# A change to a kernel

A Trainium2 kernel in raw Bass. Each change is traced through the code before it is run; then its result is given, and at the end why.

## The inputs

From the reference program:

~~~python
D_MODEL = 1024
BATCH = 1
SEQ = 128
DEPTH = 1
DEC_BATCH = 1
DEC_SEQ = 1024
PAST_LEN = 256
GRID_W = 64
W_A = 256
W_B = 256
W_C = 512
HEAD_C = 64
H_C = W_C // HEAD_C
D_MIX = W_A + W_B + W_C
CONV_A = 3
CONV_B = 31
LORA_W = 64
LORA_A = 64
N_DIR = 2
OFF_B = 4 * W_A
OFF_C = OFF_B + 3 * W_B
SHIFT_W = 3 * W_C + N_DIR * LORA_W + N_DIR * LORA_A
OFF_G = OFF_C + SHIFT_W
D_IN = OFF_G + W_C
RMS_EPS = 1e-6
LN_EPS = 1e-5
GN_EPS = 64e-5
kernel_name = "hybrid_conv_rwkv7_flow_step"
_drawn_inputs = setup_inputs
def setup_inputs(seed: int = 0) -> dict:
    key = jax.random.key(seed)
    ks = jax.random.split(key, 32)
    nrm = lambda i, shape, s: jax.random.normal(ks[i], shape, jnp.float32) * s
    L = DEPTH
    return {
        'x_prompt': nrm(0, (BATCH, SEQ, D_MODEL), 1.0),
        'x_sample': nrm(1, (DEC_BATCH, DEC_SEQ, D_MODEL), 1.0),
        'c': nrm(2, (DEC_BATCH, D_MODEL), 1.0),
        'state_rwkv': nrm(3, (DEC_BATCH, DEPTH, N_DIR, H_C, HEAD_C, HEAD_C), 0.3),
        'c_ctx': nrm(4, (D_MODEL,), 1.0),
        'ada_w': nrm(5, (L, D_MODEL, 3 * D_MODEL), 0.5 * D_MODEL ** -0.5),
        'ada_b': nrm(6, (L, 3 * D_MODEL), 0.02),
        'g_pre': 1.0 + nrm(7, (L, D_MODEL), 0.05),
        'g_post': 1.0 + nrm(8, (L, D_MODEL), 0.05),
        'w_in': nrm(9, (L, D_MODEL, D_IN), D_MODEL ** -0.5),
        'conv_a': nrm(10, (L, CONV_A, W_A), CONV_A ** -0.5),
        'conv_b': nrm(11, (L, CONV_B, W_B), CONV_B ** -0.5),
        'conv_b_bias': nrm(12, (L, W_B), 0.02),
        'ln_b_g': 1.0 + nrm(13, (L, W_B), 0.05),
        'ln_b_b': nrm(14, (L, W_B), 0.02),
        'mu': jax.random.uniform(ks[15], (L, SHIFT_W), jnp.float32, 0.1, 0.9),
        'w0': jax.random.uniform(ks[16], (L, N_DIR, W_C), jnp.float32, -4.0, 1.0),
        'w2': nrm(17, (L, N_DIR, LORA_W, W_C), 0.1 * LORA_W ** -0.5),
        'a0': nrm(18, (L, N_DIR, W_C), 0.5),
        'a2': nrm(19, (L, N_DIR, LORA_A, W_C), 0.1 * LORA_A ** -0.5),
        'k_k': 0.85 + nrm(20, (L, W_C), 0.05),
        'k_a': 1.0 + nrm(21, (L, W_C), 0.05),
        'r_k': nrm(22, (L, H_C, HEAD_C), 0.1),
        'gn_g': 1.0 + nrm(23, (L, W_C), 0.05),
        'gn_b': nrm(24, (L, W_C), 0.02),
        'w_out': nrm(25, (L, D_MIX, D_MODEL), D_MIX ** -0.5),
    }
def setup_inputs(seed=0):
    import zlib
    import numpy as np
    out = dict(_drawn_inputs(seed))
    spreads = {}
    factors = {'state_rwkv': 7.734,
     'g_post': 3.986,
     'conv_b_bias': 8.0,
     'ln_b_g': 8.0,
     'ln_b_b': 49.869,
     'w2': 4.072,
     'gn_g': 5.306,
     'gn_b': 24.182}
    for name, (base, spread) in spreads.items():
        noise = np.random.default_rng([zlib.crc32(name.encode()), seed]).standard_normal(out[name].shape)
        drawn = base * np.exp(spread * noise) if base else spread * noise
        out[name] = __import__('jax').numpy.asarray(drawn.astype(out[name].dtype))
    for name, factor in factors.items():
        out[name] = (out[name] * factor).astype(out[name].dtype)
    return out
~~~

## The kernel

This version passes the check below. Parts that the changes do not touch are left out, as marked.

~~~python
from contextlib import ExitStack
import concourse.bass as bass
from concourse import mybir
ALU = mybir.AluOpType
ACT = mybir.ActivationFunctionType
F32 = mybir.dt.float32
F32R = mybir.dt.float32r
P = 128
D_MODEL = 1024
KT = D_MODEL // P
SEQ, DEC_SEQ = 128, 1024
GRID_W = 64
ROWS = DEC_SEQ // GRID_W
TP, TS = 2, 132
W = TS + DEC_SEQ + 2
NB = 3
NC = W // NB
D_MIX = 1024
CONV_A, CONV_B = 3, 31
HEAD = 64
C = 64
PAIRS = 4
LEVELS = 6
E_HALF = 0.6065306597126334
RMS_EPS, LN_EPS, GN_EPS, KK_EPS = 1e-6, 1e-5, 64e-5, 1e-12
VEC_ROWS = {}
# ... lines 27 to 33 stand in the diff
N_CB = 2 * CONV_B
N_C = VEC_ROWS["c_ctx"][1] + VEC_ROWS["c"][1]
PIECES = [("gc", 14), ("gc", 15), ("u2", 5), ("u1", 4), ("gb", 6), ("xa", 0), ("cg", 2), ("bg", 1), ("ga", 3),
          ("mix", 7), ("mix", 8), ("mix", 9), ("mix", 10), ("mix", 11), ("mix", 12), ("mix", 13)]
TILES = [kind for kind, _ in PIECES for _ in range(2)]
MIX0 = TILES.index("mix")
MIXES = TILES.count("mix")
RING = 3
PIECE = 2048
N_ADA = KT
GATE_AFTER = 1
GATES = KT // 2
LOADS = [("ada", k) for k in range(KT)]
for _n in range(len(PIECES)):
    LOADS.append(("z", _n))
    if 0 <= _n - GATE_AFTER < GATES:
        LOADS.append(("gate", _n - GATE_AFTER))
HT_BANKS = [(k, TP, P, 0, 0) for k in range(KT)] + \
           [(k, TS + 512 * g, 512, 1 + 4 * g, 1) for g in range(2) for k in range(KT)]
# ... lines 53 to 55 left out
def hybrid_step_kernel(nc, x_prompt, x_sample, c, state_rwkv, c_ctx, ada_w, ada_b, g_pre, g_post, w_in,
                       conv_a, conv_b, conv_b_bias, ln_b_g, ln_b_b, mu, w0, w2, a0, a2, k_k, k_a,
                       r_k, gn_g, gn_b, w_out, y_prompt, y_sample, new_state):
    ctx = ExitStack()
    with ctx:
        def sb(name, *shape):
            return ctx.enter_context(nc.sbuf_tensor(name, [P, *shape], F32))
# ... lines 63 to 69 left out
        def rounded(name, at, *shape):
            return nc.alloc_sbuf_tensor_at(name, [P, *shape], F32R, offset=at)[:, :, :]
        def sem(name):
            return ctx.enter_context(nc.semaphore(name))
        ps = ctx.enter_context(nc.psum_tensor("ps", [P, 8, 512], F32))
        gate_dram = nc.dram_tensor("gate_scratch", [2, D_MODEL], F32, kind="Internal").ap()
        mix_dram = nc.dram_tensor("mix_scratch", [8, P, W], F32, kind="Internal").ap()
        hT = sb("hT", KT, W)
        hT_at = place(hT)
        y = hT[:, 0:4, :]
        q = hT[:, 4:8, :]
        zc = sb("zc", 18, W)
        zc_at = place(zc)
        vT, kT, rT, kkT = (zc[:, 4 * n:4 * n + 4, :] for n in range(4))
        lwT, laT = zc[:, 16, :], zc[:, 17, :]
        zflat = zc[:, :, :].rearrange("p a w -> p (a w)")
        xtok = zflat[:, 0:9 * D_MODEL].rearrange("p (i d) -> p i d", i=9)
        ARENA = 20240
        arena = sb("arena", ARENA)
        arena_at = place(arena)
        vec = sb("vec", N_VEC)
        cb = sb("cb", N_CB)
        cah = sb("cah", 6)
        smod = sb("smod", 16)
        hmu = sb("hmu", 14)
# ... lines 95 to 100 stand in the diff
        eye = sb("eye", P)
        eyes = sb("eyes", C)
        hka = sb("hka", PAIRS)
        oka = sb("oka", PAIRS)
        heads = sb("heads", P)
        tri = sb("tri", 2, 3, C)
        w2s = sb("w2s", 512)
        a2s = sb("a2s", 512)
        def carve(start=0):
            at = [start]
            def take(*shape):
                n = 1
                for s in shape:
                    n *= s
                v = arena[:, at[0]:at[0] + n]
                at[0] += n
                assert at[0] <= ARENA, at[0]
# ... lines 118 to 123 left out
        def cols(name):
            return vec[:, VEC_ROWS[name][0]:VEC_ROWS[name][0] + VEC_ROWS[name][1]]
        def col(name, i):
            return cols(name)[:, i:i + 1]
# ... lines 128 to 130 left out
        ring = take(RING, PIECE)
        take(2, PIECE)
        lo2 = take(4, W)
        raw = take(2, W)
        nsum = take(W)
        ones = take(P)
        back = take(4, P)
        kn = take(W)
        w_rest = rounded("weights_rest", arena_at, RING, PIECE)
        w_round = rounded("weights_rounded", arena_at + 4 * RING * PIECE, 2, PIECE)
        lo2_r = rounded("input_rest_2", arena_at + 4 * (RING + 2) * PIECE, 4, W)
        kk_r = rounded("input_rest_1", zc_at + 4 * 12 * W, 4, W)
        hi_of_h = rounded("input_rounded", hT_at, KT, W)
        lo_full = [kkT[:, k, :] if k < 4 else lo2[:, k - 4, :] for k in range(KT)]
        lo_of_h = [kk_r[:, k, :] if k < 4 else lo2_r[:, k - 4, :] for k in range(KT)]
        T = zc[:, 0:8, :]
# ... lines 147 to 155 stand in the diff
        part1 = ExitStack()
        def sem1(name):
            s = part1.enter_context(nc.semaphore(name))
            sems1.append(s.num)
            return s
        sems1 = []
# ... lines 162 to 168 stand in the diff
        s_wo1 = sem1("weights_rest_ready")
# ... lines 170 to 177 stand in the diff
        s_c = sem1("modulation_landed")
        s_ct = sem1("modulation_transposed")
        s_vt = sem1("vectors_transposed")
# ... lines 181 to 188 stand in the diff
        s_sd = sem1("x_deviation_ready")
        s_xn = sem1("x_normalised")
        s_xt = sem1("x_transposed")
        s_ha = sem1("hT_written_by_act")
        s_z = sem1("tile_projected")
        s_th = sem1("tanh_ready")
        s_glu = sem1("glu_ready")
        s_gb = sem1("gate_b_ready")
        s_xa = sem1("xa_copied")
        s_cx = sem1("cg_times_xa_ready")
        s_bg = sem1("bg_applied")
        s_ya = sem1("ya_ready")
        s_raw = sem1("raw_copied")
        s_sum = sem1("neighbours_summed")
        s_mix = sem1("shift_mixed")
# ... lines 204 to 223 left out
        def dest(m):
            return zc[:, m + 8 if m < 4 else m if m < 8 else m - 8 if m < 12 else m + 4, :]
        def zbanks(j):
            return ps[:, NB * (j % 2):NB * (j % 2) + NB, 0:NC]
        def as3(a):
            return a.rearrange("p (n w) -> p n w", n=NB)
        def read_by(j):
            i = j - TILES.index(TILES[j])
            if TILES[j] == "u2":
                i += TILES.count("gc")
            return {"u2": s_th, "u1": s_glu, "gb": s_gb, "xa": s_xa, "cg": s_cx, "bg": s_bg, "ga": s_ya,
                    "mix": s_raw, "gc": s_gc}[TILES[j]], i + 1
        with nc.Block() as block:
            @block.sync
            def _(sp):
                def flat(a):
                    names = "abcd"[:len(a.shape)]
                    return a if len(names) == 1 else a.rearrange(f"{' '.join(names)} -> ({' '.join(names)})")
                def load_ada(k):
# ... lines 243 to 249 stand in the diff
                    if name == "c":
                        for k in range(RING):
                            load_ada(k)
                sp.dma_start(vb[0:N_CB, :], conv_b.rearrange("a j (h p) -> (a j h) p", p=P)).then_inc(s_vec, 16)
                def spill(first, tiles, ready, count, spilled):
                    sp.wait_ge(ready, count)
                    sp.dma_start(mix_dram[first:first + 2].rearrange("m p w -> p m w"), tiles).then_inc(spilled, 16)
                for n, (kind, k) in enumerate(LOADS):
                    if n >= RING:
                        before, m = LOADS[n - RING]
                        used, per = {"ada": (s_wu, 1), "gate": (s_gu, 1), "z": (s_z, 2)}[before]
                        sp.wait_ge(used, per * (m + 1))
                    slot = ring[:, n % RING, :]
                    if kind == "ada":
                        if k >= RING:
                            load_ada(k)
                    elif kind == "gate":
                        sp.dma_start(slot.rearrange("p (k n) -> p k n", k=2),
                                     ada_w[0, 2 * k * P:2 * (k + 1) * P, 2048:3072].rearrange("(k p) n -> p k n", p=P)).then_inc(s_wl[n % RING], 16)
                    else:
# ... lines 270 to 283 stand in the diff
                        spill(6, T[:, 6:8, :], s_gc, 4, s_sg)
                    if (kind, k) == ("z", MIX0 // 2 + RING):
# ... lines 286 to 292 stand in the diff
            @block.gpsimd
            def _(pool):
                n_pool = [0]
                def link(ins):
                    n_pool[0] += 1
                    ins.then_inc(s_pool, 1)
                    pool.wait_ge(s_pool, n_pool[0])
                link(pool.memset(blocks, 1.0))
                for l in range(7):
                    b = 1 << l
                    m = blocks[:, l, :].rearrange("p (n b) -> p n b", b=b)
                    link(pool.affine_select(out=m, in_=m, compare_op=ALU.is_ge, fill=0.0, base=0,
                                            pattern=[[-b, P // b], [0, b]], channel_multiplier=1))
                    link(pool.affine_select(out=m, in_=m, compare_op=ALU.is_ge, fill=0.0, base=b - 1,
                                            pattern=[[b, P // b], [0, b]], channel_multiplier=-1))
                    if l == 0:
                        pool.tensor_copy(eye[:, :], blocks[:, 0, :]).then_inc(s_const, 1)
                link(pool.tensor_copy(heads[:, :], blocks[:, 6, :]))
                for half in range(2):
                    r = slice(64 * half, 64 * half + 64)
                    link(pool.tensor_copy(eyes[r, :], blocks[r, 0, r]))
                    link(pool.tensor_tensor(lvl[r, :, :], blocks[r, 1:7, r], blocks[r, 0:6, r], ALU.subtract))
                pool.memset(ones[:, :], 1.0 / 256)
                link(pool.memset(triw, 1.0))
                for n, (sign, base) in enumerate(((1, -1), (1, 0), (-1, -1), (-1, 0))):
                    link(pool.affine_select(out=triw[:, n, :], in_=triw[:, n, :], compare_op=ALU.is_ge, fill=0.0,
                                            base=base, pattern=[[sign, P]], channel_multiplier=-sign))
                for d in range(2):
                    for half in range(2):
                        r = slice(64 * half, 64 * half + 64)
                        for slot, kind in enumerate((0, 1, 0)):
                            link(pool.tensor_copy(tri[r, d, slot, :], triw[r, 2 * d + kind, r]))
                for n, e in enumerate((RMS_EPS, LN_EPS, KK_EPS, GN_EPS)):
                    pool.memset(epst[:, n:n + 1], e)
                link(pool.memset(back, 0.0))
                link(pool.affine_select(out=back, in_=back, compare_op=ALU.not_equal, fill=1.0, base=0,
                                        pattern=[[-32, 4], [-16, 2], [0, HEAD]], channel_multiplier=1))
                link(pool.memset(kn[:, 0:16], 0.0))
                for a in (0, TS - 2, W - 2):
                    for v, n in ((hi_of_h, KT), (kk_r, 4), (lo2_r, 4)):
                        last = pool.tensor_copy(v[:, :, a:a + 2], kn[:, 0:2 * n].rearrange("p (k c) -> p k c", c=2))
                last.then_inc(s_const, 1)
                def split_rest(p):
                    slot = ring[:, LOADS.index(("z", p)) % RING, :]
                    pool.wait_ge(s_wh, p + 1)
                    pool.tensor_tensor(w_rest[:, LOADS.index(("z", p)) % RING, :], slot,
                                       w_round[:, p % 2, :].bitcast(F32), ALU.subtract).then_inc(s_wo1, 1)
                for n, (k, at, w, _, s) in enumerate(HT_BANKS):
                    if n == KT + 2:
# ... lines 342 to 345 left out
                    pool.tensor_tensor(lo_of_h[k][:, at:at + w], lo_full[k][:, at:at + w], hi_of_h[:, k, at:at + w].bitcast(F32),
                                       ALU.subtract).then_inc(s_hs[0], 1)
                for j in range(len(TILES)):
# ... lines 349 to 351 left out
                    if m >= 0:
# ... lines 353 to 355 left out
                        pool.tensor_tensor(nsum[:, 1:W - 1], raw[:, m % 2, 0:W - 2], raw[:, m % 2, 2:W], ALU.add).then_inc(s_sum, 1)
            @block.scalar
            def _(act):
# ... lines 359 to 375 left out
                def round_weights(p):
                    n = LOADS.index(("z", p))
                    act.wait_ge(s_wl[n % RING], 16 * (n // RING + 1))
                    if p >= 2:
                        act.wait_ge(s_z, 2 * (p - 1))
                    act.activation(w_round[:, p % 2, :], ring[:, n % RING, :], ACT.Copy).then_inc(s_wh, 1)
                for n in range(len(HT_BANKS)):
                    if n == KT:
                        round_weights(0)
                    k, at, w, _, s = HT_BANKS[n]
                    act.wait_ge(s_xt, n + 1)
                    act.activation(hi_of_h[:, k, at:at + w], ps[:, n % 8, 0:w], ACT.Identity,
                                   bias=shf[:, k, s:s + 1], scale=scl[:, k, s:s + 1]).then_inc(s_ha, 1)
                def kk_norm(a):
# ... lines 390 to 393 left out
                    act.activation(zc[:, 17, :], kT[:, a, :], ACT.Square, scale=col("k_k", a)).then_inc(s_kq, 1)
# ... lines 395 to 438 left out
                    if h and (j + 3) // 2 < len(PIECES):
                        round_weights((j + 3) // 2)
                    if j == MIX0 - 1:
                        layer_norm()
                    if MIX0 + 5 <= j <= MIX0 + 8:
                        kk_norm(j - MIX0 - 5)
                    if j == MIX0 + 13:
                        act.wait_ge(s_mix, 13)
                        act.activation(lwT, lwT, ACT.Tanh).then_inc(s_lwt, 1)
            @block.tensor
            def _(pe):
                pe.wait_ge(s_const, 1)
                pe.wait_ge(s_c, 32)
                pe.transpose(ps[:, 5, 0:N_C], va[0:N_C, :], eye[0:N_C, 0:N_C]).then_inc(s_ct, 1)
                pe.wait_ge(s_smod, 1)
# ... lines 454 to 470 stand in the diff
                        pe.wait_ge(s_sc, 1)
                    if n >= 8:
                        pe.wait_ge(s_hf, n - 7)
                    for i in range(w // P):
                        last = pe.transpose(ps[:, n % 8, P * i:P * i + P], xtok[:, i0 + i, P * k:P * k + P], eye[:, :])
                    last.then_inc(s_xt, 1)
                def layer_norm(step):
                    if step < NB:
                        n = step
                        cut = slice(n * NC, (n + 1) * NC)
                        if n == 0:
                            pe.wait_ge(s_cv, 2)
                        else:
                            pe.wait_ge(s_lx, n)
                        pe.matmul(ps[:, 6, 0:NC], ones[:, :], T[:, 4, cut], start=True, stop=False)
# ... lines 486 to 494 left out
                def kk_norm(a):
                    pe.wait_ge(s_kq, a + 1)
                    for n in range(NB):
# ... lines 498 to 501 left out
                        pe.matmul(ps[32 * a:32 * a + 32, 6 + n % 2, 0:NC], heads[:, 48:80], zc[:, 17, n * NC:(n + 1) * NC],
# ... lines 503 to 505 left out
                for j in range(len(TILES)):
                    p = j // 2
                    cut = slice(P * (j % 2), P * (j % 2) + P)
                    w_hi = w_round[:, p % 2, :].rearrange("p (k n) -> p k n", k=KT)
                    w_lo = w_rest[:, LOADS.index(("z", p)) % RING, :].rearrange("p (k n) -> p k n", k=KT)
# ... lines 511 to 515 left out
                    for b in range(NB):
                        o, cols_b = ps[:, NB * (j % 2) + b, 0:NC], slice(NC * b, NC * (b + 1))
                        if j == 0 and b < 2:
                            pe.wait_ge(s_hf, (2 * KT + 1, len(HT_BANKS))[b])
                            for by in range(2):
                                pe.wait_ge(s_hs[by], rests(by, (2 * KT, len(HT_BANKS))[b]))
                        for k in range(KT):
                            pe.matmul(o, w_hi[:, k, cut], hi_of_h[:, k, cols_b], start=(k == 0), stop=False)
                            pe.matmul(o, w_hi[:, k, cut], lo_of_h[k][:, cols_b], start=False, stop=False)
                            last = pe.matmul(o, w_lo[:, k, cut], hi_of_h[:, k, cols_b], start=False, stop=(k == KT - 1))
                        if b == NB - 1:
                            last.then_inc(s_z, 1)
                        if j == MIX0 or (j == MIX0 + 1 and b == 0):
                            layer_norm(NB * (j - MIX0) + b)
                        if MIX0 + 6 <= j <= MIX0 + 9 and b == 0:
                            kk_norm(j - MIX0 - 6)
                    g = p - GATE_AFTER
                    if j % 2 and 0 <= g < GATES:
# ... lines 534 to 543 stand in the diff
                    for n in range(NB):
                        at = NB * a + n
                        if at >= 2:
                            pe.wait_ge(s_kn, at - 1)
                        pe.matmul(ps[:, 6 + at % 2, 0:NC], back[:, a, :], kn[:, n * NC:(n + 1) * NC],
                                  start=True, stop=True).then_inc(s_kp, 1)
            @block.vector
            def _(dve):
                n_dve = [0]
                def link(ins):
                    n_dve[0] += 1
                    ins.then_inc(s_dve, 1)
                    dve.wait_ge(s_dve, n_dve[0])
                dve.wait_ge(s_ct, 1)
                dve.tensor_copy(vec[:, 0:N_C], ps[:, 5, 0:N_C]).then_inc(s_vc, 1)
                dve.wait_ge(s_vc, 1)
                dve.wait_ge(s_tm, 1)
                link(dve.scalar_tensor_tensor(out=smod[:, :], in0=small[:, 18:34], scalar=1.0, in1=vec[:, 0:16],
                                              op0=ALU.add, op1=ALU.mult))
                dve.tensor_scalar(smod[:, :], smod[:, :], 0.5, None, ALU.mult).then_inc(s_smod, 1)
                dve.wait_ge(s_ss, 9)
                dve.tensor_scalar(ss, ss, 1.0 / D_MODEL, RMS_EPS, ALU.mult, ALU.add).then_inc(s_ms, 1)
                dve.wait_ge(s_sd, 1)
                link(dve.reciprocal(rs, ss))
                for i in range(9):
                    dve.tensor_scalar(xtok[:, i, :], xtok[:, i, :], rs[:, i:i + 1], None, ALU.mult).then_inc(s_xn, 1)
                dve.wait_ge(s_vt, 1)
                dve.tensor_copy(vec[:, N_C:], ps[:, 6, N_C:N_VEC]).then_inc(s_vc, 1)
                dve.wait_ge(s_vt, 2)
                dve.tensor_scalar(cb[:, :], ps[:, 7, 0:N_CB], 0.5, None, ALU.mult)
                dve.wait_ge(s_vc, 2)
                dve.tensor_scalar(cah[:, :], cols("conv_a"), 0.5, None, ALU.mult)
                dve.tensor_scalar(hmu[:, :], cols("mu"), 0.5, None, ALU.mult)
                dve.tensor_scalar(hka[:, :], cols("k_a"), 0.5, None, ALU.mult)
# ... lines 578 to 589 stand in the diff
                for n in range(len(HT_BANKS)):
                    k, at, w, _, s = HT_BANKS[n]
                    dve.wait_ge(s_ha, n + 1)
                    dve.tensor_scalar(lo_full[k][:, at:at + w], ps[:, n % 8, 0:w], scl[:, k, s:s + 1], shf[:, k, s:s + 1],
                                      ALU.mult, ALU.add).then_inc(s_hf, 1)
                    if REST_BY[n] == 1:
                        dve.wait_ge(s_hf, n + 1)
                        dve.tensor_tensor(lo_of_h[k][:, at:at + w], lo_full[k][:, at:at + w], hi_of_h[:, k, at:at + w].bitcast(F32),
                                          ALU.subtract).then_inc(s_hs[1], 1)
                U1 = TILES.index("u1")
                taps_after = dict(zip(range(U1, MIX0), (5, 6, 6, 6, 7, 7, 3, 3, 6, 6, 4, 3)))
                assert sum(taps_after.values()) == 2 * CONV_B
                taps_done = [0]
                def conv_some(n):
                    for _ in range(n):
                        g, tap = divmod(taps_done[0], CONV_B)
# ... lines 606 to 610 left out
                def conv_taps(g, first, last):
                    x, o = T[:, 2 + g, :], T[:, 4 + g, :]
                    order = [CONV_B // 2] + [t for t in range(CONV_B) if t != CONV_B // 2]
                    for t in order[first:last]:
                        w = cb[:, 2 * t + g:2 * t + g + 1]
                        off = t - CONV_B // 2
                        if off == 0:
                            link(dve.tensor_scalar(o, x, w, col("conv_b_bias", g), ALU.mult, ALU.add))
                            continue
                        for at, n, step in ((TP, SEQ, 1), (TS, ROWS, GRID_W)):
# ... lines 621 to 623 left out
                            a, b = at + lo * step, at + hi * step
                            done = dve.scalar_tensor_tensor(out=o[:, a:b], in0=x[:, a + off * step:b + off * step], scalar=w,
                                                            in1=o[:, a:b], op0=ALU.mult, op1=ALU.add)
                        if t == order[-1]:
                            done.then_inc(s_cv, 1)
                        else:
                            link(done)
                def conv_a_half(g):
                    x, o = xa[:, g, :], ya[:, g, :]
                    link(dve.tensor_scalar(o, x, cah[:, 2 + g:3 + g], None, ALU.mult))
                    xg, og = (a[:, TS:TS + DEC_SEQ].rearrange("p (r w) -> p r w", w=GRID_W) for a in (x, o))
                    for t, off in ((0, -1), (2, 1)):
                        w = cah[:, 2 * t + g:2 * t + g + 1]
                        dve.scalar_tensor_tensor(out=o[:, TP:TP + SEQ], in0=x[:, TP + off:TP + SEQ + off], scalar=w,
                                                 in1=o[:, TP:TP + SEQ], op0=ALU.mult, op1=ALU.add)
                        lo, hi = max(0, -off), GRID_W - max(0, off)
                        link(dve.scalar_tensor_tensor(out=og[:, :, lo:hi], in0=xg[:, :, lo + off:hi + off], scalar=w,
                                                      in1=og[:, :, lo:hi], op0=ALU.mult, op1=ALU.add))
                def layer_norm():
                    for n in range(NB):
                        cut = slice(n * NC, (n + 1) * NC)
                        dve.wait_ge(s_lm, n + 1)
                        dve.tensor_tensor(T[:, 0:2, cut], T[:, 4:6, cut],
                                          ps[:, 6, 0:NC].unsqueeze(1).to_broadcast([P, 2, NC]), ALU.subtract).then_inc(s_lx, 1)
                        dve.wait_ge(s_ls, n + 1)
                        link(dve.reciprocal(raw[:, 0, cut], raw[:, 0, cut]))
                        link(dve.tensor_tensor(T[:, 0:2, cut], T[:, 0:2, cut],
                                               raw[:, 0, cut].unsqueeze(1).to_broadcast([P, 2, NC]), ALU.mult))
                    for g in range(2):
                        dve.tensor_scalar(T[:, g, :], T[:, g, :], col("ln_b_g", g), col("ln_b_b", g),
                                          ALU.mult, ALU.add).then_inc(s_lr, 1)
                    for g in range(2):
                        dve.wait_ge(s_lt, g + 1)
                        link(dve.scalar_tensor_tensor(out=T[:, 2 + g, :], in0=T[:, 2 + g, :], scalar=1.0, in1=T[:, g, :],
                                                      op0=ALU.add, op1=ALU.mult))
                        dve.scalar_tensor_tensor(out=T[:, 6 + g, :], in0=T[:, 2 + g, :], scalar=0.25, in1=T[:, 6 + g, :],
                                                 op0=ALU.mult, op1=ALU.mult).then_inc(s_yb, 1)
                def kk_ready():
                    for at in range(NB * PAIRS):
                        a, cut = at // NB, slice(at % NB * NC, at % NB * NC + NC)
                        dve.wait_ge(s_kp, at + 1)
                        dve.scalar_tensor_tensor(out=kkT[:, a, cut], in0=kT[:, a, cut], scalar=col("k_k", a),
                                                 in1=ps[:, 6 + at % 2, 0:NC], op0=ALU.mult, op1=ALU.mult).then_inc(s_kn, 1)
                for j, kind in enumerate(TILES):
                    h, z = j % 2, zbanks(j)
# ... lines 669 to 676 stand in the diff
                        dve.wait_ge(s_th, 5 + h)
                        dve.scalar_tensor_tensor(out=as3(T[:, 2 + h, :]), in0=as3(T[:, h, :]), scalar=1.0, in1=z,
                                                 op0=ALU.add, op1=ALU.mult).then_inc(s_glu, 1)
                    elif kind == "gb":
                        dve.wait_ge(s_th, 7 + h)
                        dve.scalar_tensor_tensor(out=as3(T[:, 6 + h, :]), in0=as3(T[:, 6 + h, :]), scalar=1.0, in1=z,
                                                 op0=ALU.add, op1=ALU.mult).then_inc(s_gb, 1)
                    elif kind == "cg":
# ... lines 685 to 691 stand in the diff
                    elif kind == "ga":
                        dve.wait_ge(s_th, 9 + h)
                        link(dve.scalar_tensor_tensor(out=as3(xa[:, 2 + h, :]), in0=as3(xa[:, 2 + h, :]), scalar=1.0, in1=z,
                                                      op0=ALU.add, op1=ALU.mult))
                        dve.wait_ge(s_bg, h + 1)
                        dve.tensor_tensor(ya[:, h, :], ya[:, h, :], xa[:, 2 + h, :], ALU.mult).then_inc(s_ya, 1)
                    elif kind == "mix":
                        if i == MIXES - 1:
                            kk_ready()
                        dve.wait_ge(s_sum, i + 1)
                        o = dest(i)[:, 1:W - 1]
                        dve.scalar_tensor_tensor(out=o, in0=nsum[:, 1:W - 1], scalar=hmu[:, i:i + 1], in1=o,
                                                 op0=ALU.mult, op1=ALU.add).then_inc(s_mix, 1)
                        if i == 11:
                            dve.wait_ge(s_kd, NB * PAIRS)
                            dve.reciprocal(kn, kn).then_inc(s_kr, 1)
                    elif kind == "gc":
                        dve.wait_ge(s_th, i + 1)
                        dve.scalar_tensor_tensor(out=as3(T[:, 4 + i, :]), in0=as3(T[:, 4 + i, :]), scalar=1.0, in1=z,
                                                 op0=ALU.add, op1=ALU.mult).then_inc(s_gc, 1)
# ... lines 712 to 795 left out
        S = [take(2, PAIRS, C) for _ in range(2)]
# ... lines 797 to 801 left out
        def first(n, d):
            return STARTS[n][d] not in [at for pair in STARTS[:n] for at in pair]
# ... lines 804 to 816 left out
        with nc.Block() as block:
            @block.sync
            def _(sp):
                for d in DIRS:
                    for g, r in enumerate(HALVES):
                        sp.dma_start(sio[r, d], state_in[d, g]).then_inc(q_sl, 16)
                sp.wait_ge(q_fc, 1)
                for d in DIRS:
                    for g, r in enumerate(HALVES):
                        sp.dma_start(state_out[d, g], sio[r, d]).then_inc(q_ns, 16)
                sp.wait_ge(q_ns, 64)
            @block.tensor
            def _(pe):
# ... lines 830 to 895 left out
                def outputs_begin(n):
                    state = S[min(n // PC, 1)]
                    earlier(pe, q_ye, 2 * n)
                    for d, a in BLOCKS_OF:
                        for r in HALVES:
                            pe.matmul(bank(3)[r, d, a, :], state[r, d, a, :], QK[n % 2][r, d, a, 1, :],
                                      start=((d, a) == (0, 0)), stop=False, skip_group_check=True)
                    for d, a in BLOCKS_OF:
                        for r in HALVES:
                            last = pe.matmul(bank(3)[r, d, a, :], VT[n % 2][r, d, a, :], KA[n % 2][r, d, a, 1, :],
                                             start=False, stop=False, skip_group_check=True)
# ... lines 907 to 914 left out
                def outputs_end(n):
                    pe.wait_ge(q_uc, n + 1)
                    for d, a in BLOCKS_OF:
                        for r in HALVES:
                            last = pe.matmul(bank(3)[r, d, a, :], UT[r, d, a, :], TA[n % 2][r, d, a, 1, :],
                                             start=False, stop=((d, a) == (1, PAIRS - 1)), skip_group_check=True)
# ... lines 921 to 1089 left out
            def _(pool):
                for v in (ls, S[0], keep):
                    last = pool.memset(v, 1.0 if v is keep else 0.0)
                for at in (0, TP + SEQ, W - 2):
                    pool.memset(hT[:, :, at:at + 2], 0.0)
# ... lines 1095 to 1098 left out
                def mask_level(n, l):
# ... lines 1100 to 1107 left out
                    pool.tensor_tensor(flat(Um[l % 3]), TA[n % 2][:, :, :, 0, :].rearrange("p d a c -> p (d a) c"),
                                       lvl[:, l, :].unsqueeze(1).to_broadcast([P, 2 * PAIRS, C]), ALU.mult).then_inc(q_um, 1)
# ... lines 1110 to 1113 left out
                def bonus_keys(n):
                    for d in DIRS:
                        pool.wait_ge(q_kd, 2 * n + d + 1)
                        if first(n, d):
                            pool.tensor_tensor(chunk(q, n, d), kd[:, d], chunk(rT, n, d), ALU.mult).then_inc(q_bt, 1)
                        else:
                            pool.tensor_tensor(bt, kd[:, d], chunk(rT, n, d), ALU.mult).then_inc(q_bt, 1)
                            pool.wait_ge(q_bt, 2 * n + d + 1)
                            pool.tensor_tensor(chunk(q, n, d), chunk(q, n, d), bt, ALU.add).then_inc(q_bonus, 1)
# ... lines 1123 to 1135 left out
            def _(dve):
                def wide(name):
                    return cols(name).rearrange("p (d a) -> p d a", d=2).unsqueeze(3).to_broadcast([P, 2, PAIRS, C])
                def by_direction(b):
                    return ps[:, b, :].rearrange("p (a d c) -> p d a c", a=PAIRS, d=2)
                def add_bias(n, which):
                    dve.wait_ge(q_lora, 2 * n + which + 1)
                    dve.tensor_tensor((xw, av)[which], by_direction(4 + which), wide(("w0", "a0")[which]),
                                      ALU.add).then_inc((q_xw, q_xa)[which], 1)
                def sum_decays(n):
                    dve.wait_ge(q_p1, n + 1)
                    earlier(dve, q_dend, 2 * n)
                    dve.tensor_tensor_scan(LA.rearrange("p d a c -> p (d a c)"), keep,
                                           xw.rearrange("p d a c -> p (d a c)"), 0.0, ALU.mult, ALU.add).then_inc(q_cum, 1)
                def split_decays(n):
                    dve.wait_ge(q_cum, n + 1)
                    dve.tensor_tensor(LB[:, 0], LA[:, 0], xw[:, 0], ALU.subtract)
                    dve.tensor_tensor(LB[:, 1], LA[:, 1, :, C - 1:C].to_broadcast([P, PAIRS, C]), LA[:, 1], ALU.subtract).then_inc(q_half, 1)
                    dve.wait_ge(q_half, n + 1)
                    dve.tensor_tensor(LA[:, 1], LB[:, 1], xw[:, 1], ALU.add).then_inc(q_log, 1)
# ... lines 1156 to 1159 left out
                def queries(n):
                    dve.wait_ge(q_exp, 3 * (n + 1))
                    earlier(dve, q_y12, n - 1)
                    for d in DIRS:
                        dve.tensor_tensor(QK[n % 2][:, d, :, 0, :], chunk(kkT, n, d), eB[:, d], ALU.mult).then_inc(q_q, 1)
                        dve.tensor_tensor(QK[n % 2][:, d, :, 1, :], chunk(rT, n, d), eA[:, d], ALU.mult).then_inc(q_q, 1)
# ... lines 1166 to 1170 left out
                def mask(n, slot, product_of, to, done):
                    earlier(dve, (q_y3, q_y12)[slot], n - 1)
                    for d in DIRS:
                        dve.wait_ge(product_of, 2 * n + d + 1)
                        dve.tensor_tensor(to[n % 2][:, d].rearrange("p a s c -> p a (s c)"),
                                          ps[:, 4 + 2 * slot + d, :].rearrange("p (a k) -> p a k", a=PAIRS),
                                          tri[:, d, 0:2, :].rearrange("p s c -> p (s c)").unsqueeze(1).to_broadcast([P, PAIRS, P]),
                                          ALU.mult).then_inc(done, 1)
                def eye8():
                    return eyes[:, :].unsqueeze(1).to_broadcast([P, 2 * PAIRS, C])
# ... lines 1181 to 1193 left out
                def add_state(n):
# ... lines 1195 to 1197 left out
                    dve.tensor_tensor(flat(state), flat(state), flat(bank(2)), ALU.add).then_inc(q_sa, 1)
                def decay_state(n):
# ... lines 1200 to 1202 left out
                    dve.tensor_tensor(flat(state), flat(state),
                                      dend[:, n % 2].rearrange("p d a -> p (d a)").unsqueeze(2).to_broadcast([P, 2 * PAIRS, C]),
                                      ALU.mult).then_inc(q_st, 1)
                def add_outputs(n):
                    dve.wait_ge(q_y3, n + 1)
                    for d in DIRS:
# ... lines 1209 to 1211 left out
                        else:
                            dve.tensor_tensor(yc, yc, bank(3)[:, d], ALU.add).then_inc(q_ye, 1)
# ... lines 1214 to 1264 left out
        take(8 * D_MODEL - 2 * W)
# ... lines 1266 to 1270 left out
        xr = take(XO, D_MODEL)
        gout = take(2, D_MODEL)
        gg = take(2, D_MODEL)
        yab = kkT
        wo = zflat[:, 4 * W:4 * W + 8 * D_MODEL].rearrange("p (k n) -> p k n", k=8)
        wo_hi = rounded("w_out_rounded", zc_at + 4 * 16 * W, 8, D_MODEL)
        wo_lo = rounded("w_out_rest", zc_at + 4 * 4 * W, 8, D_MODEL)
# ... lines 1278 to 1282 left out
        WO_ORDER = (2, 3, 0, 1)
# ... lines 1284 to 1331 left out
        with nc.Block() as block:
            @block.sync
            def _(sp):
                def store(i):
                    sp.wait_ge(s_or, i + 1)
                    sp.dma_start(y_prompt[0] if i == 0 else y_sample[0, P * (i - 1):P * i, :],
                                 xr[:, i % XO, :]).then_inc(s_st2[i % XO], 16)
                def load_gate(b):
                    cut = CUTS[b]
                    sp.dma_start(gt[:, :, cut], mix_dram[4:8, :, cut].rearrange("m p w -> p m w")).then_inc(s_gl[b], 16)
                for c in range(WO_PARTS):
                    at = 2 * P * WO_ORDER[c]
                    sp.dma_start(wo[:, wo_part(c), :],
                                 w_out[0, at:at + 2 * P, :].rearrange("(k p) n -> p k n", p=P)).then_inc(s_wo[c], 16)
                load_gate(0)
                sp.dma_start(yab, mix_dram[0:4].rearrange("m p w -> p m w")).then_inc(s_ab, 16)
                load_gate(1)
                load_gate(2)
                sp.dma_start(gg, gate_dram[:, :].unsqueeze(0).to_broadcast([P, 2, D_MODEL])).then_inc(s_gg, 16)
                for i in range(9):
                    if i >= XO:
                        sp.wait_ge(s_st2[i % XO], 16 * (i // XO))
                    sp.dma_start(xr[:, i % XO, :], x_prompt[0] if i == 0 else x_sample[0, P * (i - 1):P * i, :]).then_inc(s_xr[i % XO], 16)
# ... lines 1355 to 1358 left out
                for i in range(XO):
                    sp.wait_ge(s_st2[i], 16 * 3)
            @block.tensor
            def _(pe):
# ... lines 1363 to 1400 left out
                def output(i):
                    pe.wait_ge(f_yl, needs[i])
                    at = first_col[i]
                    if i >= 2:
                        pe.wait_ge(s_og, i - 1)
                    for n in range(8):
# ... lines 1407 to 1413 left out
                        hi, rest = (v[:, k % 4, at:at + P] for v in (hi, rest))
# ... lines 1415 to 1433 left out
            def _(act):
# ... lines 1435 to 1443 left out
                def affine(n):
                    a, cut = BLOCKS[n]
                    act.wait_ge(f_n, n + 1)
                    act.activation(y[:, a, cut], y[:, a, cut], ACT.Identity, bias=col("gn_b", a), scale=col("gn_g", a)).then_inc(f_af, 1)
                def mean_square(i):
# ... lines 1449 to 1455 left out
                    act.activation(ss2[:, i:i + 1], ss2[:, i:i + 1], ACT.Sqrt, bias=epst[:, 0:1], scale=1.0 / D_MODEL).then_inc(s_os, 1)
# ... lines 1457 to 1499 left out
            def _(pool):
# ... lines 1501 to 1505 left out
                for n, (a, cut) in enumerate(BLOCKS):
                    pool.wait_ge(f_af, n + 1)
                    pool.wait_ge(f_bd, n + 1)
                    pool.tensor_tensor(y[:, a, cut], y[:, a, cut], vT[:, a, cut], ALU.add).then_inc(f_bo, 1)
# ... lines 1510 to 1514 left out
            def _(dve):
                def centre(n):
                    a, cut = BLOCKS[n]
                    dve.wait_ge(f_pm, n + 1)
                    dve.scalar_tensor_tensor(out=y[:, a, cut], in0=ps[:, 4, 0:width(cut)], scalar=-1.0 / HEAD, in1=y[:, a, cut],
                                             op0=ALU.mult, op1=ALU.add).then_inc(f_xc, 1)
# ... lines 1521 to 1536 left out
                def finish(i):
# ... lines 1538 to 1546 left out
                    dve.tensor_tensor(xr[:, slot, :], xr[:, slot, :], gout[:, i % 2, :], ALU.add).then_inc(s_or, 1)
# ... lines 1548 to 1575 left out
_INS = ["x_prompt", "x_sample", "c", "state_rwkv", "c_ctx", "ada_w", "ada_b", "g_pre", "g_post", "w_in",
        "conv_a", "conv_b", "conv_b_bias", "ln_b_g", "ln_b_b", "mu", "w0", "w2", "a0", "a2", "k_k", "k_a",
        "r_k", "gn_g", "gn_b", "w_out"]
_OUTS = [(1, SEQ, D_MODEL), (1, DEC_SEQ, D_MODEL), (1, 1, 2, 8, 64, 64)]
# ... lines 1580 to 1595 left out
~~~

## The check

Each version is built for the chip and then run in the instruction-level simulator with its race detector on. The run must end, and the outputs must be finite and agree with the reference within bounds. A version can fail by a data race, a semaphore race, a deadlock, NaN or inf, wrong values, a read of memory that it has not written, or a refusal by the build. The simulator fills memory that was never written with NaN and refuses most reads of bytes that still belong to an earlier tile. The race detector takes semaphore waits and drains, with what follows from them, as order. Queue order serves between TensorE's matmuls and transposes, except in the row-tile case below; on another engine it does not order a compute instruction's write after an earlier compute instruction's read, whatever the distance. It also counts as data races, when nothing orders them, two engines on one PSUM bank and 32-partition quadrant, reads included; two matmuls from different row tiles of one tiling mode into one bank and quadrant; and two Pool instructions in which different Q7 cores both read or both write the same 16 partitions, the cores being counted from each operand's start partition. A wait on an engine's compute instruction covers its earlier compute instructions. Most reads of SBUF or PSUM bytes last written under another tensor's name are refused, padding included.

## Change 1, to the kernel above

~~~diff
--- before.py
+++ after.py
@@ -27,7 +27,7 @@
 _n = 0
 for _name, _rows in (("c_ctx", 8), ("c", 8), ("g_pre", 8), ("conv_b_bias", 2), ("ln_b_g", 2), ("ln_b_b", 2),
                      ("mu", 14), ("w0", 8), ("a0", 8), ("k_k", 4), ("k_a", 4), ("r_k", 4), ("gn_g", 4),
-                     ("gn_b", 4), ("conv_a", 6)):
+                     ("gn_b", 4), ("conv_a", 6), ("ada_b", 24), ("g_post", 8)):
     VEC_ROWS[_name] = (_n, _rows)
     _n += _rows
 N_VEC = _n
@@ -95,6 +95,8 @@
         omu = sb("omu", 14)
         shf = sb("shf", KT, 2)
         scl = sb("scl", KT, 2)
+        modc = sb("modc", 2 * KT, 2)
+        gcol = sb("gcol", KT, 2)
         small = sb("small", 36)
         epst = sb("epst", 4)
         lvl = sb("lvl", LEVELS, C)
@@ -147,9 +149,6 @@
         xa, ya = rT, zc[:, 16:18, :]
         va, vb = raw[:, 0, 0:P], raw[:, 0, P:2 * P]
         junk = kn[:, 16:16 + D_MODEL]
-        spare = rT.rearrange("p a w -> p (a w)")
-        row, adab = spare[0:2, 0:2048], spare[0:2, 2048:4096]
-        grow, gpost = zc[0:2, 16, 0:D_MODEL], zc[0:2, 17, 0:D_MODEL]
         blocks = raw[:, 1, 0:7 * P].rearrange("p (l j) -> p l j", l=7)
         triw = nsum[:, 0:4 * P].rearrange("p (l j) -> p l j", l=4)
         ss, rs = small[:, 0:9], small[:, 9:18]
@@ -162,7 +161,6 @@
         s_vec = sem1("vectors_landed")
         s_w2 = sem1("lora_landed")
         s_x = [sem1(f"x_landed_{i}") for i in range(3)]
-        s_adab = sem1("ada_b_landed")
         s_wl = [sem1(f"weights_landed_{i}") for i in range(RING)]
         s_wu = sem1("weights_used")
         s_wh = sem1("weights_rounded")
@@ -170,8 +168,8 @@
         s_hf = sem1("hT_copied_full")
         s_hs = [sem1("hT_rest_by_pool"), sem1("hT_rest_by_dve")]
         s_gu = sem1("gate_weights_used")
-        s_gr = sem1("gate_row_ready")
-        s_gst = sem1("gate_row_stored")
+        s_gr = sem1("gate_columns_ready")
+        s_gst = sem1("gate_stored")
         s_const = sem1("constants_built")
         s_pool = sem1("pool_chain")
         s_dve = sem1("dve_chain")
@@ -181,8 +179,6 @@
         s_vc = sem1("vectors_copied")
         s_tm = sem1("tanh_of_modulation")
         s_smod = sem1("silu_of_modulation")
-        s_row = sem1("ada_rows_copied")
-        s_at = sem1("ada_transposed")
         s_sc = sem1("scale_shift_ready")
         s_ss = sem1("squares_summed")
         s_ms = sem1("mean_square_ready")
@@ -243,7 +239,7 @@
                     sp.dma_start(ring[:, k % RING, :], ada_w[0, k * P:(k + 1) * P, 0:2048]).then_inc(s_wl[k % RING], 16)
                 given = {"c_ctx": c_ctx, "c": c, "g_pre": g_pre, "conv_b_bias": conv_b_bias, "ln_b_g": ln_b_g,
                          "ln_b_b": ln_b_b, "mu": mu, "w0": w0, "a0": a0, "k_k": k_k, "k_a": k_a, "r_k": r_k,
-                         "gn_g": gn_g, "gn_b": gn_b, "conv_a": conv_a}
+                         "gn_g": gn_g, "gn_b": gn_b, "conv_a": conv_a, "ada_b": ada_b, "g_post": g_post}
                 for name, (r0, n) in VEC_ROWS.items():
                     sp.dma_start(va[r0:r0 + n, :], flat(given[name]).rearrange("(r p) -> r p", p=P)).then_inc(
                         s_c if name in ("c_ctx", "c") else s_vec, 16)
@@ -270,14 +266,11 @@
                         at = 256 * PIECES[k][1]
                         sp.dma_start(slot.rearrange("p (k n) -> p k n", k=KT),
                                      w_in[0, :, at:at + 256].rearrange("(k p) n -> p k n", p=P)).then_inc(s_wl[n % RING], 16)
-                    if n == 0:
-                        for s in range(2):
-                            sp.dma_start(adab[s:s + 1, :], ada_b[:, 0:2048]).then_inc(s_adab, 16)
-                            sp.dma_start(grow[s:s + 1, :], ada_b[:, 2048:3072]).then_inc(s_adab, 16)
-                            sp.dma_start(gpost[s:s + 1, :], g_post).then_inc(s_adab, 16)
                     if (kind, k) == ("z", GATE_AFTER + GATES + 2):
                         sp.wait_ge(s_gr, 1)
-                        sp.dma_start(gate_dram, grow).then_inc(s_gst, 16)
+                        for s in range(2):
+                            sp.dma_start(gate_dram[s].rearrange("(m p) -> p m", p=P), gcol[:, :, s],
+                                         allow_slow_non_contiguous=True).then_inc(s_gst, 16)
                     if (kind, k) == ("z", 4):
                         spill(4, T[:, 4:6, :], s_gc, 2, s_sg)
                     if (kind, k) == ("z", 5):
@@ -286,7 +279,7 @@
                         spill(0, ya, s_ya, 2, s_sa)
                     if (kind, k) == ("z", MIX0 // 2 + RING + 1):
                         spill(2, T[:, 6:8, :], s_yb, 2, s_sb)
-                sp.wait_ge(s_gst, 16)
+                sp.wait_ge(s_gst, 32)
                 sp.wait_ge(s_sg, 32)
                 sp.wait_ge(s_sa, 16)
                 sp.wait_ge(s_sb, 16)
@@ -454,17 +447,13 @@
                 mods = smod[:, :].rearrange("p (s k) -> p k s", k=KT)
                 for k in range(KT):
                     pe.wait_ge(s_wl[k % RING], 16 * (k // RING + 1))
-                    for b in range(4):
-                        last = pe.matmul(ps[0:2, b, :], mods[:, k, :], ring[:, k % RING, 512 * b:512 * b + 512],
-                                         start=(k == 0), stop=(k == KT - 1))
+                    for m in range(2 * KT):
+                        last = pe.matmul(ps[:, 0, 2 * m:2 * m + 2], ring[:, k % RING, P * m:P * m + P], mods[:, k, :],
+                                         start=(k == 0 and m == 0), stop=(k == KT - 1), skip_group_check=True)
                     last.then_inc(s_wu, 1)
                 pe.wait_ge(s_vec, 16 * (len(VEC_ROWS) - 1))
                 pe.transpose(ps[:, 6, 0:N_VEC], va[0:N_VEC, :], eye[0:N_VEC, 0:N_VEC]).then_inc(s_vt, 1)
                 pe.transpose(ps[:, 7, 0:N_CB], vb[0:N_CB, :], eye[0:N_CB, 0:N_CB]).then_inc(s_vt, 1)
-                pe.wait_ge(s_row, 1)
-                for m in range(16):
-                    last = pe.transpose(ps[:, 4, 2 * m:2 * m + 2], row[:, P * m:P * m + P], eye[0:2, 0:2])
-                last.then_inc(s_at, 1)
                 pe.wait_ge(s_xn, 9)
                 for n, (k, at, w, i0, _) in enumerate(HT_BANKS):
                     if n == 4:
@@ -534,10 +523,10 @@
                         n = LOADS.index(("gate", g))
                         pe.wait_ge(s_wl[n % RING], 16 * (n // RING + 1))
                         for k in (2 * g, 2 * g + 1):
-                            for b in range(2):
-                                at = D_MODEL * (k % 2) + 512 * b
-                                last = pe.matmul(ps[0:2, 6 + b, :], mods[:, k, :], ring[:, n % RING, at:at + 512],
-                                                 start=(k == 0), stop=(k == KT - 1))
+                            for m in range(KT):
+                                at = D_MODEL * (k % 2) + P * m
+                                last = pe.matmul(ps[:, 6, 2 * m:2 * m + 2], ring[:, n % RING, at:at + P], mods[:, k, :],
+                                                 start=(k == 0 and m == 0), stop=(k == KT - 1), skip_group_check=True)
                         last.then_inc(s_gu, 1)
                 pe.wait_ge(s_kr, 1)
                 for a in range(PAIRS):
@@ -578,12 +567,11 @@
                 dve.tensor_scalar(oka[:, :], cols("k_a"), -0.5, 1.0, ALU.mult, ALU.add)
                 dve.tensor_scalar(omu[:, :], cols("mu"), -1.0, 1.0, ALU.mult, ALU.add)
                 dve.wait_ge(s_wu, KT)
-                dve.wait_ge(s_adab, 96)
-                dve.tensor_tensor(row, ps[0:2, 0:4, :].rearrange("p b n -> p (b n)"), adab, ALU.add).then_inc(s_row, 1)
-                dve.wait_ge(s_at, 1)
-                cols4 = ps[:, 4, 0:32].rearrange("p (m s) -> p m s", s=2)
-                dve.tensor_copy(shf[:, :, :], cols4[:, 0:KT, :])
-                dve.scalar_tensor_tensor(out=scl[:, :, :], in0=cols4[:, KT:, :], scalar=1.0,
+                ada_bias = cols("ada_b").unsqueeze(2).to_broadcast([P, 3 * KT, 2])
+                link(dve.tensor_tensor(modc[:, :, :], ps[:, 0, 0:4 * KT].rearrange("p (m s) -> p m s", s=2),
+                                       ada_bias[:, 0:2 * KT, :], ALU.add))
+                dve.tensor_copy(shf[:, :, :], modc[:, 0:KT, :])
+                dve.scalar_tensor_tensor(out=scl[:, :, :], in0=modc[:, KT:, :], scalar=1.0,
                                          in1=cols("g_pre").unsqueeze(2).to_broadcast([P, KT, 2]),
                                          op0=ALU.add, op1=ALU.mult).then_inc(s_sc, 1)
                 dve.wait_ge(s_sc, 1)
@@ -669,8 +657,10 @@
                     i = j - TILES.index(kind)
                     if j == 2 * (GATE_AFTER + GATES):
                         dve.wait_ge(s_gu, GATES)
-                        link(dve.tensor_tensor(grow, ps[0:2, 6:8, :].rearrange("p b n -> p (b n)"), grow, ALU.add))
-                        dve.tensor_tensor(grow, grow, gpost, ALU.mult).then_inc(s_gr, 1)
+                        link(dve.tensor_tensor(gcol[:, :, :], ps[:, 6, 0:2 * KT].rearrange("p (m s) -> p m s", s=2),
+                                               ada_bias[:, 2 * KT:, :], ALU.add))
+                        dve.tensor_tensor(gcol[:, :, :], gcol[:, :, :],
+                                          cols("g_post").unsqueeze(2).to_broadcast([P, KT, 2]), ALU.mult).then_inc(s_gr, 1)
                     if kind in ("u1", "gb", "cg", "bg", "ga", "gc"):
                         dve.wait_ge(s_z, j + 1)
                     if kind == "u1":
@@ -685,7 +675,7 @@
                         dve.wait_ge(s_xa, h + 1)
                         dve.tensor_tensor(as3(xa[:, h, :]), as3(xa[:, h, :]), z, ALU.mult).then_inc(s_cx, 1)
                         dve.wait_ge(s_cx, h + 1)
-                        dve.wait_ge(s_gst, 16)
+                        dve.wait_ge(s_gst, 32)
                         conv_a_half(h)
                     elif kind == "bg":
                         dve.tensor_tensor(as3(ya[:, h, :]), as3(ya[:, h, :]), z, ALU.mult).then_inc(s_bg, 1)
~~~

### Trace

**1. Hunks in order.**
- `VEC_ROWS` gains `ada_b` (24 rows) and `g_post` (8), so `N_VEC` grows.
- New SBUF tensors `modc` [P,16,2] and `gcol` [P,8,2].
- The views `spare`, `row`, `adab`, `grow`, `gpost` go.
- Semaphores `s_adab`, `s_row`, `s_at` go; `s_gr` and `s_gst` are renamed in text only.
- `given` gains two names; their loads increment `s_vec`.
- SP: the `ada_b`/`g_post` row loads go. The gate store becomes two strided DMAs, each giving `s_gst` 16. The final wait is 32.
- PE modulation: 16 matmuls per k into bank 0, columns 0:32, instead of four into banks 0-3. The wait on `s_row` and the 16 transposes into bank 4 go.
- PE gates: 8 matmuls per k into bank 6, columns 0:16, instead of banks 6 and 7.
- DVE: the `row` add and the waits on `s_adab` and `s_at` go. It reads bank 0 into `modc`, then writes `shf` and `scl`. The gate uses `gcol`. The `cg` wait is `s_gst` 32.

**2. Vector rows.** c_ctx and c end at 16; g_pre 24; conv_b_bias 26; ln_b_g 28; ln_b_b 30; mu 44; w0 52; a0 60; k_k 64; k_a 68; r_k 72; gn_g 76; gn_b 80; conv_a 86; ada_b 110; g_post 118. So `va[0:118]` fits 128 partitions and `ps[:, 6, 0:118]` fits one bank. Is the `s_vec` count right? Fifteen non-modulation names plus the `vb` load give 16 × 16 = 256, and the wait is `16 * (len(VEC_ROWS) - 1)` = 16 × 16 = 256. It matches.

**3. Space.** The printed tensors are hT 8·1158·4 = 37056 B, zc 18·1158·4 = 83376 B, arena 80960 B: 201392 B per partition. The small ones, with vec 472, modc 128 and gcol 64, are vec 472, cb 248, cah 24, smod 64, hmu 56, omu 56, shf 64, scl 64, modc 128, gcol 64, small 144, epst 16, lvl 1536, eye 512, eyes 256, hka 16, oka 16, heads 512, tri 1536, w2s 2048, a2s 2048: 9880 B. The total is 211272 against about 208 KiB, leaving about 1,500 B. Lines 63 to 69 are left out; on the printed allocations it fits.

**4. Modulation matmuls.** For k = 0, m = 0 `start` is true and the whole bank 0 has its written bits cleared, over all four quadrants because M = 128. For k = 0, m = 1..15 `start` is false, the bits of those columns are clear and the write overwrites. For k = 1..7 it accumulates. The last is k = 7, m = 15, columns 30:32. The Trainium skill's PSUM page gives exactly this idiom for groups sharing a bank: one `first_mm`, disjoint columns. The stationary is [128,128] and the moving operand `mods[:, k, :]` is [128,2]; the result is the transposed column layout, `out[p, s]`. Values stand when the bank is left alone until read.

**5. Who reads bank 0, and when?** DVE:
`dve.wait_ge(s_wu, KT)` then `dve.tensor_tensor(modc[:, :, :], ps[:, 0, 0:4 * KT]...)`. So the write-before-read side is ordered by `s_wu` = 8.

Now the reverse side: what stops the next write of bank 0? On PE, after the last `s_wu` increment: `pe.wait_ge(s_vec, 256)`, a transpose into bank 6, one into bank 7 (`s_vt` 1, 2), `pe.wait_ge(s_xn, 9)`, and then the `HT_BANKS` loop. At n = 0 the entry is (0, TP, 128, 0, 0) and the instruction is `pe.transpose(ps[:, n % 8, ...], xtok[:, 0, 0:128], ...)`, a write of `ps[:, 0, 0:128]`. It overlaps columns 0:32.

The waits inside the loop are `if n == 4: pe.wait_ge(s_sc, 1)` and `if n >= 8: pe.wait_ge(s_hf, n - 7)`. Hunk lines 454 to 470 end at `if n == 4:` and the next printed line is its body, so no line is hidden between. Neither applies at n = 0, 1, 2, 3.

**6. Does `s_xn` order it?** DVE increments `s_xn` in the nine `xtok` scalings, which precede `dve.wait_ge(s_vt, 1)`, the copy of `vec[:, N_C:]`, the wait on `s_vt` 2, `cb`, `cah`, `hmu`, `hka`, `oka`, `omu`, and only then the `modc` add. `s_xn` = 9 is reached long before the bank 0 read. `s_vt` runs from PE to DVE, and gives nothing back.

Before the change the old `pe.wait_ge(s_row, 1)` followed DVE's read of banks 0-3, and `s_sc` at n = 4 guarded bank 4, the bank of the transposed columns. The `s_row` wait has gone, while the `s_sc` wait still stands at 4 although the columns now live in bank 0.

**7. The actual timing.** DVE can start its tail only after `s_vt` = 1 and 2, that is, after PE has issued both transposes. If `s_xn` is already 9, PE goes straight on to the bank 0 transpose, while DVE still has two PSUM copies and five small operations before the `modc` add. The likely result is that bank 0 holds x columns when read. DVE and PE also touch one bank and quadrant with nothing ordering them, which is a race whatever the timing. ACT's `hi_of_h` for n = 0 follows `s_xt`; its other waits are left out and do not matter to this pair.

**8. Gate bank 6.** First gate matmul at j = 3, after PE waited for `s_hf` of all `HT_BANKS` at j = 0, so the earlier DVE reads of bank 6 are over. z tiles use banks 0-5 only. Start clears once at k = 0, m = 0; later gates (p = 2, 3, 4) accumulate. DVE reads after `s_gu` = 4 at j = 10. The next PE write of bank 6 is `layer_norm` at j = 18 behind `s_cv` 2, which DVE raises in taps after that read. Closed.

**9. Gate store.** `gcol` is complete at `s_gr` 1; two DMAs give 32, and both waits ask for 32. Load z7 stands three places after gate 3 in `LOADS`, and DVE reaches the `cg` wait at j = 12 after raising `s_gr` at j = 10, so no cycle arises. The dram rearrange and the `gcol[:, :, s]` source are both 128 × 8.

**10. DVE neighbours.** `link` orders `modc` before `shf` and `scl`; `ada_bias` reads `vec` after `s_vc` = 2; the second `gcol` instruction follows a `link`. The removed views leave `rT` and zc 16/17 unread before their later writes.

**11. Weighing.** One fault stands: PE's transpose at n = 0 writes bank 0 with no order after DVE's `modc` read of it. Wrong values would follow from the same overlap, but the unordered access is there on every schedule and is met first. The forecast is a data race on PSUM bank 0.

Verdict before the run: it fails with a data race (chance of passing: 4 in 100).

### Result

The version failed with a data race.

~~~text
PsumBankConflict: PSUM bank conflict (core 0): DVE READ(ps) and the earlier PE WRITE(ps) both use PSUM bank 0, partitions 0-31, and nothing orders them: the earlier instruction is PE instruction #132 and engine DVE is only synchronized with PE instructions through #131.
Prior Instruction I-755 :  PE Matmult wait:S[x_normalised]>=9 out=[dt.float32@ps_set:[[4096, 128], [1, 128]]] in=[dt.float32@eye_set:[[128, 128], [1, 128]], dt.float32@zc_set:[[20844, 128], [1, 128]]] start_tensor_calc=True stop_tensor_calc=True is_transpose=True tile_size=(128, 128) tile_position=(0, 0)  update:S[x_transposed]++1
Current Instruction I-3389 : DVE TensorTensor wait:S[weights_used]>=8 out=[dt.float32@modc_set:[[32, 128], [1, 32]]] in=[dt.float32@ps_set:[[4096, 128], [1, 32]], dt.float32@vec_set+86:[[118, 128], [1, 16], [0, 2]]] op=AluOpType.add  update:S[dve_chain]++1
~~~

## Trying a fix

Steps 5 and 6 found it: PE instruction #132, after `x_normalised` >= 9, is the n = 0 transpose into bank 0, and the DVE TensorTensor after `weights_used` >= 8 reads 32 columns there into `modc`. The `s_sc` wait still stands at n = 4.

~~~diff
--- before.py
+++ after.py
@@ -457,5 +457,5 @@
                 pe.wait_ge(s_xn, 9)
                 for n, (k, at, w, i0, _) in enumerate(HT_BANKS):
-                    if n == 4:
+                    if n == 0:
                         pe.wait_ge(s_sc, 1)
                     if n >= 8:
~~~

DVE raises `s_sc` with `scl`, after the linked `modc` read of bank 0 and its copies out of banks 6 and 7, so a wait at n = 0 orders every bank's reuse. No deadlock is added: the DVE work before `s_sc` needs only `s_wu`, `s_vt` and earlier events, all raised before the loop. Counts and space are unchanged. The remaining risk is a hidden fault in the strided gate store, the row loads or left-out lines; steps 8 to 10 found none. Chance of passing: 88 in 100.

The patched version passed the check.

The pass confirms that holding n = 0 behind `s_sc` cures the fault without deadlock in the simulator; the patched version was not run on a chip. The transposes at n = 0 to 3 can no longer overlap DVE's work up to `s_sc`. "orders every bank's reuse" is too wide: from n = 8 on, `s_hf` does. Another place: put the sums and their read in bank 4, keeping the guard at 4.

## Why change 1 failed

What protected these lines before the change was `pe.wait_ge(s_row, 1)`: it held PE until DVE had read banks 0-3.

The deciding rule, given in the check, is that two engines on one PSUM bank and quadrant need an order. The Trainium skill's PSUM page says such overlap raises a collision error and corrupts reads, and the transpose can also overwrite the sums, so a chip is at risk too (not run).

The trace in hindsight. The forecast was right. Steps 5 and 6 decided it, and they hold. Step 3's sum recounts to 211272 B of about 208 KiB, but rested on left-out lines 63 to 69. The patched version keeps the gate hunks, so its pass fits steps 8 and 9, and its build settles the space doubt. The message calls PE's write the earlier access, the order that step 7 expected, but it prints no values, so it does not show that x columns were read.

To carry over. When a change removes an engine's wait or moves a PSUM result to another bank, find the next access to that bank by another engine than the reader's and check that some order still puts it after the read; a guard at a later loop trip covers only the accesses from that trip on.
